# A change to a kernel

A Trainium2 kernel in Tile for eight cores. Each change is traced through the code before it is run; then its result is given, and at the end why.

## The inputs

From the reference program:

~~~python
D_MODEL = 1024
BATCH = 1
SEQ = 256
DEPTH = 2
POOL_WINDOWS = (2, 4, 8, 16)
POOL_GROUP_DIM = D_MODEL // 8
POOL_WIDTH = POOL_GROUP_DIM * len(POOL_WINDOWS)
ATTN_HEADS = 8
ATTN_HEAD_DIM = 64
ATTN_WIDTH = ATTN_HEADS * ATTN_HEAD_DIM
DILATED_BRANCHES = ((128, 1), (512, 4), (2048, 16))
ATTN_BLOCK = 128
EVEN_IN_WIDTH = POOL_WIDTH + 3 * ATTN_WIDTH
MIX_WIDTH = POOL_WIDTH + ATTN_WIDTH
SSM_EXPAND = 2
SSM_INNER = SSM_EXPAND * D_MODEL
SSM_HEAD_DIM = 64
SSM_HEADS = SSM_INNER // SSM_HEAD_DIM
SSM_GROUPS = 8
SSM_STATE = 128
SSM_CONV = 4
SSM_CHUNK = 128
SSM_CONV_DIM = SSM_INNER + 2 * SSM_GROUPS * SSM_STATE
SSM_IN_WIDTH = SSM_INNER + SSM_CONV_DIM + SSM_HEADS
PEER_HEADS = 8
PEER_N_KEYS = 128
PEER_N_EXPERTS = PEER_N_KEYS * PEER_N_KEYS
PEER_KEY_DIM = 256
PEER_HALF = PEER_KEY_DIM // 2
PEER_TOPK = 16
PEER_TOKEN_BLOCK = 128
PEER_V_SCALE = PEER_HEADS ** -0.5
N_EVEN = (DEPTH + 1) // 2
N_ODD = DEPTH // 2
EPS = 1e-6
~~~

The reference program's inputs, by name, type and shape, before any split over the cores:

~~~text
x: bfloat16 [1, 256, 1024]
attn_norm: bfloat16 [2, 1024]
ffn_norm: bfloat16 [2, 1024]
even_w_in: bfloat16 [1, 1024, 2048]
pool_w: bfloat16 [1, 4, 128, 128]
pool_scale: bfloat16 [1, 512]
q_gain: bfloat16 [1, 64]
k_gain: bfloat16 [1, 64]
even_w_out: bfloat16 [1, 1024, 1024]
ssm_w_in: bfloat16 [1, 1024, 6176]
conv_w: bfloat16 [1, 4, 4096]
conv_b: bfloat16 [1, 4096]
dt_bias: bfloat16 [1, 32]
a_log: bfloat16 [1, 32]
d_skip: bfloat16 [1, 32]
gate_gain: bfloat16 [1, 2048]
ssm_w_out: bfloat16 [1, 2048, 1024]
peer_w_q: bfloat16 [2, 1024, 2048]
peer_sub_keys: bfloat16 [2, 2, 128, 128]
peer_u: bfloat16 [2, 16384, 1024]
peer_v: bfloat16 [2, 16384, 1024]
~~~

## The kernel

This version passes the check below. Parts that the changes do not touch are left out, as marked.

~~~python
import numpy as np
import ml_dtypes
from concourse import mybir
import concourse.bass as bass
AX = ("core_a", "core_b", "hbm")
BF = mybir.dt.bfloat16
FH = mybir.dt.float16
F32 = mybir.dt.float32
I32 = mybir.dt.int32
OP = mybir.AluOpType
ACT = mybir.ActivationFunctionType
ALL = [list(range(8))]
EPS = 1e-6
ENGS = {mybir.EngineType.PE, mybir.EngineType.Activation, mybir.EngineType.DVE, mybir.EngineType.Pool, mybir.EngineType.SP}
DBG = None
def input_shard_spec():
    return {
        "pool_w": (None, ("core_a", "core_b"), "hbm", None),
        "pool_scale": (None, ("core_a", "core_b")),
        "dt_bias": (None, AX),
        "a_log": (None, AX),
        "d_skip": (None, AX),
# ... lines 23 to 28 left out
def _tables():
    q = np.arange(128)[:, None]
    k = np.arange(128)[None, :]
    bias = np.zeros((8, 128, 384), np.float32)
    for h in range(8):
        slope = 2.0 ** (-(h + 1))
        for b, (q0, k0) in enumerate(((0, 0), (128, 0), (128, 128))):
# ... lines 36 to 38 left out
            cnt += (d >= 0) & (d % 16 == 0)
            bias[h, :, b * 128:(b + 1) * 128] = np.where(cnt > 0, -slope * d + np.log(np.maximum(cnt, 1)), -1e30)
    pm = np.zeros((8, 128, 384), np.float16)
    for c in range(8):
# ... lines 43 to 61 left out
    ctab = np.concatenate([
        np.ascontiguousarray(cbf.astype(ml_dtypes.bfloat16)).reshape(128, -1).view(np.uint16),
        c16.reshape(128, -1).view(np.uint16),
        np.ascontiguousarray(ioi).view(np.uint16)], axis=1)
    htab = np.concatenate([bias.view(np.uint16), pm.view(np.uint16)], axis=2)
    return np.ascontiguousarray(ctab), np.ascontiguousarray(htab)
def kernel(tc, ins, outs):
    nc = tc.nc
    V, A, P, T, SP = nc.vector, nc.scalar, nc.gpsimd, nc.tensor, nc.sync
# ... lines 71 to 75 left out
    with ExitStack() as es:
# ... lines 77 to 80 left out
        def acc(shape=(128, 512), dt=F32):
            return psA.tile(list(shape), dt, name="acc", tag="acc")
        def mmt(shape=(128, 512), dt=F32):
            return psB.tile(list(shape), dt, name="mmt", tag="mmt")
# ... lines 85 to 88 left out
        rA = [pr.tile([128, 1024], FH, name=f"rA{i}") for i in range(4)]
        rH = [[pr.tile([128, 8, 128], FH, name=f"rH{i}{a}") for a in range(2)] for i in range(3)]
        rO = [pr.tile([128, 1024], BF, name=f"rO{i}") for i in range(2)]
        rI = [pr.tile([128, 48], FH, name=f"rI{i}") for i in range(4)]
        rG = [pr.tile([128, 8, 256], FH, name=f"rG{i}") for i in range(2)]
        shared = rA + rH[0] + rH[1] + rH[2] + rO + rI + rG
        cc = es.enter_context(tc.collective(replica_groups=ALL, shared_outs=[t[:] for t in shared], sems=40))
        semi = iter(cc.sems)
        trig = {}
        SYNC = mybir.DependencyInfo(mybir.DependencyClass.Sync, mybir.DependencyReason.DATA)
        def xfer(name, dst, src, **kw):
            s = next(semi)
            inc = cc.remote_dma_broadcast_einops(dst, src, remote_sem=s, **kw)
            trig[name] = cc.last_trigger
            cc.wait_inc(s, inc, acquire=[dst])
        def gate(dma, name):
            if name:
                t = trig[name] if isinstance(name, str) else name
                tc.add_manual_dep(dma.ins, getattr(t, "ins", t).name, SYNC, reason="dma turn")
        es.enter_context(tc.manual_schedule(engines=ENGS))
        def phase(name):
            cm = tc.sbuf_pool(name=name, bufs=1, reuse_waits="tile")
            return cm, cm.__enter__()
        m0cm, m0 = phase("m0")
        g3 = pw.tile([128, 3, 8], BF, name="g3")
        gA0 = m0.tile([128, 8], BF, name="gA0")
        ct = pw.tile([128, 384 + 768 + 256], mybir.dt.uint16, name="ct")
        idt = pw.tile([128, 128], mybir.dt.uint16, name="idt")
        xt = [m0.tile([128, 1024], BF, name=f"xt{a}") for a in range(2)]
# ... lines 118 to 120 left out
        A.dma_start(out=gA0[:], in_=ins["attn_norm"][0].rearrange("(p k) -> p k", k=8))
        A.preload_act_table_set("natural_log_exp_and_others")
        w0 = m0.tile([128, 8, 4, 64], BF, name="w0")
        w0src = ins["even_w_in"][0].rearrange("(p k) (s e) -> p (k s) e", k=8, s=4)
# ... lines 125 to 127 left out
        vrB = pw.tile([32, 128], BF, name="vrB")
# ... lines 129 to 142 left out
        ht = m0.tile([128, 1152], mybir.dt.uint16, name="ht")
# ... lines 144 to 146 left out
        pwt = m0.tile([64, 128], BF, name="pwt")
        SP.dma_start(out=pwt[:], in_=ins["pool_w"][0, 0])
        wo_g = m0.tile([128, 1024], BF, name="wo_g")
        SP.dma_start(out=wo_g[:], in_=ins["even_w_out"][0, bass.ds((pid // 2) * 128, 128), :])
        wo_h = m0.tile([128, 1024], BF, name="wo_h")
        SP.dma_start(out=wo_h[64:128, :], in_=ins["even_w_out"][0, bass.ds(pid * 64 + 512, 64), :])
        xo = m0.tile([32, 1024], BF, name="xo")
# ... lines 154 to 158 left out
        UT = {}
        VV = {}
        lands = {}
        def load_u(layer, j0, n, g, land=None, dve=True):
            t = None
            if land is not None:
                t = lands.get((layer, land))
                if t is None:
                    t = lands[layer, land] = puv.tile([128, 4, 1024], BF, name=f"v{land}", tag=f"v{land}")
            off = (j0 - 6) % 4 if layer == 0 else j0 % 4
            for i in range(0, n, 2):
                if land is None:
                    t = pu.tile([128, 2, 1024], BF, name="un", tag="un")
                o = off + i if land is not None else 0
                gi = g[i // 2] if isinstance(g, list) else g
                if dve:
                    src = ins["peer_u"][layer, (j0 + i) * 128:(j0 + i + 2) * 128].rearrange("(e p) (b c) -> b p e c", p=32, b=4)
                    for b in range(4):
                        gate(SP.dma_start(out=t[32 * b:32 * b + 32, o:o + 2].rearrange("p j (e c) -> p (j e) c", e=4), in_=src[b]), gi)
                else:
                    src = ins["peer_u"][layer].rearrange("(j p) d -> p j d", p=128)
                    gate(SP.dma_start(out=t[:, o:o + 2], in_=src[:, j0 + i:j0 + i + 2]), gi)
                for q in range(2):
                    u_tiles[layer, j0 + i + q] = (t, o + q)
        def load_v(layer, q, g):
            src = ins["peer_v"][layer].rearrange("(j p) d -> p j d", p=128)
            v_ = puv.tile([128, 4, 1024], BF, name=f"v{q}", tag=f"v{q}")
            gate(SP.dma_start(out=v_[:], in_=src[:, 4 * q:4 * q + 4]), g)
            VV[layer, q] = v_
        pend = []
        def fill_pe(layer, n):
            for _ in range(n):
# ... lines 191 to 194 left out
                if j % 4 == 0:
                    UT[layer, j // 4] = puv.tile([128, 4, 8, 128], BF, name=f"ut{j // 4}", tag=f"ut{j // 4}")
                pt = psT.tile([128, 8, 128], BF, name="pt", tag="pt")
# ... lines 198 to 203 left out
        def fill_dve(layer, n):
            for _ in range(n):
                j = u_next[layer]
                u_next[layer] += 1
                if j % 4 == 0:
                    UT[layer, j // 4] = puv.tile([128, 4, 8, 128], BF, name=f"ut{j // 4}", tag=f"ut{j // 4}")
                un, uj = u_tiles[layer, j]
                src = un[:, uj].bitcast(F32).rearrange("p (e i q) -> p q e i", e=4, q=4)
                V.transpose(UT[layer, j // 4][:, j % 4].rearrange("p k e -> p (k e)").bitcast(F32).rearrange("p (q e i) -> p q e i", q=4, e=4), src)
        def ut(layer, j, k):
            t = UT[layer, j // 4][:, j % 4]
            if (layer, j) in u_pe:
                return t[:, k]
            return t.rearrange("p k e -> p (k e)").rearrange("p (q e h) -> p q h e", q=4, h=2)[:, k // 2, k % 2]
        def fill_ev(eng):
            for e in eng:
                if not pend:
                    return
                dst, pt = pend.pop(0)
                if e == "A":
                    A.copy(dst, pt[:])
                else:
                    V.tensor_copy(dst, pt[:])
        def fill(layer, n, eng="AV"):
            for i in range(n):
                fill_pe(layer, 1)
                fill_ev(eng[i % len(eng)])
        wqs = [pw.tile([128, 8, 256], BF, name="wq0", tag="wq")]
        kr = pw.tile([128, 4, 128], BF, name="kr")
        SP.dma_start(out=wqs[0][:], in_=ins["peer_w_q"][0].rearrange("(p k) e -> p k e", k=8))
        SP.dma_start(out=kr[:], in_=ins["peer_sub_keys"].rearrange("l i k e -> k (l i) e"))
        load_u(0, 0, 6, "", dve=False)
        vr2 = pw.tile([32, 128], BF, name="vr2")
        V.memset(vr2[:], 0.0)
        wx = pw.tile([128, 8, 512], BF, name="wx")
        wz = pw.tile([128, 8, 260], BF, name="wz")
        wso = pw.tile([128, 2, 1024], BF, name="wso")
        hp = pw.tile([128, 3, 4], BF, name="hp")
        wsrc = ins["ssm_w_in"][0].rearrange("(p k) e -> p k e", k=8)
        def load_ssm_small():
            for i, nm in enumerate(("dt_bias", "a_log", "d_skip")):
                SP.dma_start(out=hp[:, i], in_=ins[nm][:, :].to_broadcast([128, 4]))
            for s in range(4):
                off = pid * 256 + s * 128 if s < 2 else pid * 128 + (2048 if s == 2 else 3072)
                SP.dma_start(out=vr2[4 * s:4 * s + 4, :], in_=ins["conv_w"][0, :, bass.ds(off, 128)])
                SP.dma_start(out=vr2[16 + s:17 + s, :], in_=ins["conv_b"][:, bass.ds(off, 128)])
            SP.dma_start(out=vr2[20:22, :], in_=ins["gate_gain"].rearrange("o (k p) -> (o k) p", p=128))
        def load_ssm_in(i, g):
            if i == 0:
                gate(SP.dma_start(out=wz[:, :, 256:260], in_=wsrc[:, :, bass.ds(pid * 4 + 6144, 4)]), g)
                gate(SP.dma_start(out=wx[:, :, 256:384], in_=wsrc[:, :, bass.ds(pid * 128 + 4096, 128)]), g)
            elif i == 1:
                gate(SP.dma_start(out=wx[:, :, 384:512], in_=wsrc[:, :, bass.ds(pid * 128 + 5120, 128)]), g)
            elif i == 2:
                gate(SP.dma_start(out=wx[:, :, 0:256], in_=wsrc[:, :, bass.ds(pid * 256 + 2048, 256)]), g)
            else:
                gate(SP.dma_start(out=wz[:, :, 0:256], in_=wsrc[:, :, bass.ds(pid * 256, 256)]), g)
        def load_wso(g):
            gate(SP.dma_start(out=wso[:], in_=ins["ssm_w_out"][0].rearrange("(c p) d -> p c d", p=128)), g)
        def load_wq1(g):
            wqs.append(pw.tile([128, 8, 256], BF, name="wq1", tag="wq"))
            gate(SP.dma_start(out=wqs[1][:], in_=ins["peer_w_q"][1].rearrange("(p k) e -> p k e", k=8)), g)
        wz0 = m0.tile([128, 512], BF, name="wz0")
        V.memset(wz0[:], 0.0)
        def warm(n, late=False):
            wps = acc()
            for _ in range(n):
                T.matmul(wps[:], ones16 if late else wz0[:, 0:128], c16[:, 0:4].rearrange("p c f -> p (c f)") if late else wz0[:], start=True, stop=True)
        warm(7)
        epsc = pw.tile([128, 1], F32, name="epsc")
        V.memset(epsc[:], EPS)
        ssq = m0.tile([128, 2], F32, name="ssq")
        junk = m0.tile([128, 1024], BF, name="junk")
        xg = m0.tile([128, 2, 8, 128], FH, name="xg")
        rx = m0.tile([128, 2], F32, name="rx")
        kk = m0.tile([128, 2, 64], F32, name="kk")
        lnx = m0.tile([128, 2], F32, name="lnx")
        gAf = m0.tile([128, 8], F32, name="gAf")
# ... lines 282 to 284 left out
        for a in range(2):
            xv_ = xt[a][:].rearrange("p (f k) -> p k f", k=8)
            for q in range(2):
                pt = (mmt if a == 0 else acc)((128, 4, 128), BF)
                for k in range(4):
                    T.transpose(pt[:, k], xv_[:, q * 4 + k], identb)
                if a == 1 and q == 1:
                    for k in range(4):
                        A.activation(xg[:, a, 4 + k], pt[:, k], ACT.Copy, scale=gAf[:, 4 + k:5 + k])
                else:
                    V.tensor_tensor(xg[:, a, q * 4:q * 4 + 4], pt[:], gAf[:, q * 4:q * 4 + 4].unsqueeze(2).to_broadcast([128, 4, 128]), op=OP.mult)
        A.activation(lnx[:], ssq[:], ACT.Ln, scale=1.0 / 1024, bias=epsc[:])
        A.activation(rx[:], lnx[:], ACT.Exp, scale=-0.5)
        av = m0.tile([128, 2, 2, 64], FH, name="av")
        qkn = m0.tile([128, 2, 2, 64], FH, name="qkn")
        sq2 = m0.tile([128, 4], F32, name="sq2")
        lq = m0.tile([128, 4], F32, name="lq")
        rq = m0.tile([128, 4], F32, name="rq")
        rqx = m0.tile([128, 4], F32, name="rqx")
        junk2 = m0.tile([128, 64], BF, name="junk2")
        junk3 = m0.tile([128, 64], BF, name="junk3")
        vt = pw.tile([128, 32], F32, name="vt")
        gq = pw.tile([64, 1], F32, name="gq")
# ... lines 308 to 320 left out
        pwT = m0.tile([128, 64], FH, name="pwT")
        wcat = m0.tile([128, 1024], FH, name="wcat")
        P.tensor_copy(wcat[64:128, :], wo_h[64:128, :])
        qT = m0.tile([64, 256], FH, name="qT")
        kT = m0.tile([64, 256], FH, name="kT")
        for a in range(2):
            A.activation(junk2[:], prj[a][:, 1], ACT.Square, scale=rx[:, a:a + 1], accum_out=sq2[:, a * 2:a * 2 + 1])
            V.tensor_scalar_mul(kk[:, a], prj[a][:, 2], rx[:, a:a + 1])
            V.scalar_tensor_tensor(junk3[:], kk[:, a], 1.0, kk[:, a], op0=OP.mult, op1=OP.mult,
                                   accum_out=sq2[:, a * 2 + 1:a * 2 + 2])
        A.activation(lq[:], sq2[:], ACT.Ln, scale=1.0 / 64, bias=epsc[:])
        A.activation(rq[:], lq[:], ACT.Exp, scale=-0.5)
        V.tensor_copy(vt[:], vtb_ps[:])
# ... lines 334 to 338 left out
        warm(2)
        T.matmul(wps2[0][:], pwT[:], wo_g[:, 0:512], start=True, stop=True)
        A.copy(wcat[0:64, 0:512], wps2[0][:])
        for a in range(2):
            V.tensor_tensor(qkn[:, a], prj[a][:, 1:3], rqx[:, 2 * a:2 * a + 2].unsqueeze(2).to_broadcast([128, 2, 64]), op=OP.mult)
            for i in range(2):
                T.transpose(pqk[:, i, a * 128:(a + 1) * 128], qkn[:, a, i], ident)
        T.matmul(wps2[1][:], pwT[:], wo_g[:, 512:1024], start=True, stop=True)
        V.tensor_scalar_mul(qT[:], pqk[:, 0], gq[:, 0:1])
        A.copy(kT[:], pqk[:, 1])
# ... lines 349 to 351 left out
        sc = [acc((128, 128)), acc((128, 256))]
        T.matmul(sc[0][:], qT[:, 0:128], kT[:, 0:128], start=True, stop=True)
        T.matmul(sc[1][:], qT[:, 128:256], kT[:], start=True, stop=True)
        catp = acc((128, 256))
        T.matmul(catp[0:64, :], av[:, 0, 0], pm[:, 0:256], start=True, stop=False)
        T.matmul(catp[0:64, 128:256], av[:, 1, 0], pm[:, 256:384], start=False, stop=True)
        warm(2)
        sb = [m0.tile([128, 128], F32, name="sb0"), m0.tile([128, 256], F32, name="sb1")]
        mx = m0.tile([128, 2], F32, name="mx")
        nmx = m0.tile([128, 2], F32, name="nmx")
        pr_t = [m0.tile([128, 128], FH, name="pr0"), m0.tile([128, 256], FH, name="pr1")]
        lsum = m0.tile([128, 2], F32, name="lsum")
        rl = m0.tile([128, 2], F32, name="rl")
        dg = m0.tile([128, 2, 128], FH, name="dg")
        pTp = [acc((128, 128)), acc((128, 256))]
        pT = [m0.tile([128, 128], FH, name="pT0"), m0.tile([128, 256], FH, name="pT1")]
        catT = [m0.tile([128, 128], FH, name=f"catT{a}") for a in range(2)]
        def soft_max(a):
            V.tensor_reduce(mx[:, a:a + 1], sb[a][:], axis=mybir.AxisListType.X, op=OP.max)
            V.tensor_scalar_mul(nmx[:, a:a + 1], mx[:, a:a + 1], -1.0)
            A.activation(pr_t[a][:], sb[a][:], ACT.Exp, bias=nmx[:, a:a + 1], accum_out=lsum[:, a:a + 1])
        def soft_norm(a):
            V.reciprocal(rl[:, a:a + 1], lsum[:, a:a + 1])
            V.tensor_scalar_mul(dg[:, a], ident, rl[:, a:a + 1])
            for b in range(a + 1):
                T.matmul(pTp[a][:, b * 128:(b + 1) * 128], pr_t[a][:, b * 128:(b + 1) * 128], dg[:, a], start=True, stop=True)
            A.copy(pT[a][:], pTp[a][:])
        def soft_out(a):
            for b in range(a + 1):
                T.matmul(catp[64:128, a * 128:(a + 1) * 128], av[:, b, 1], pT[a][:, b * 128:(b + 1) * 128], start=(b == 0), stop=(b == a))
            V.tensor_copy(catT[a][:], catp[:, a * 128:(a + 1) * 128])
        kTs = pw.tile([128, 4, 128], BF, name="kTs")
        V.tensor_tensor(sb[0][:], sc[0][:], bias_t[:, 0:128], op=OP.add)
        V.tensor_reduce(mx[:, 0:1], sb[0][:], axis=mybir.AxisListType.X, op=OP.max)
        V.tensor_scalar_mul(nmx[:, 0:1], mx[:, 0:1], -1.0)
        A.activation(pr_t[0][:], sb[0][:], ACT.Exp, bias=nmx[:, 0:1], accum_out=lsum[:, 0:1])
        A.copy(wcat[0:64, 512:1024], wps2[1][:])
        V.tensor_tensor(sb[1][:], sc[1][:], bias_t[:, 128:384], op=OP.add)
# ... lines 390 to 396 left out
        V.tensor_scalar_mul(dg[:, 0], ident, rl[:, 0:1])
        A.activation(pr_t[1][:], sb[1][:], ACT.Exp, bias=nmx[:, 1:2], accum_out=lsum[:, 1:2])
        T.matmul(pTp[0][:], pr_t[0][:], dg[:, 0], start=True, stop=True)
        A.copy(pT[0][:], pTp[0][:])
        warm(1)
        V.reciprocal(rl[:, 1:2], lsum[:, 1:2])
        V.tensor_scalar_mul(dg[:, 1], ident, rl[:, 1:2])
        def cat(a):
            for b in range(a + 1):
                T.matmul(catp[64:128, a * 128:(a + 1) * 128], av[:, b, 1], pT[a][:, b * 128:(b + 1) * 128], start=(b == 0), stop=(b == a))
        cat(0)
        V.tensor_copy(catT[0][:], catp[:, 0:128])
        for b in range(2):
            T.matmul(pTp[1][:, b * 128:(b + 1) * 128], pr_t[1][:, b * 128:(b + 1) * 128], dg[:, 1], start=True, stop=True)
        A.copy(pT[1][:], pTp[1][:])
        A.copy(kTs[:], kps[:])
        def send_half(name, ps2, rcv):
            sn = pn.tile([128, 1024], FH, name="sn", tag="sn")
            V.tensor_copy(sn[:, 0:512], ps2[0][:])
            A.copy(sn[:, 512:1024], ps2[1][:])
            xfer(name, rcv[:], sn[:], rearrange="R (S i) f -> S (R i) f")
        gn = pw.tile([128, 3, 8], F32, name="gn")
        h = [pw.tile([128, 8, 16], F32, name=f"h{a}") for a in range(2)]
        fill_pe(0, 1)
        for a in range(2):
            ps2 = [acc(), acc()]
            for hf in range(2):
                mm_half = T.matmul(ps2[hf][:], catT[a][:], wcat[:, hf * 512:(hf + 1) * 512], start=True, stop=True)
            if a == 0:
                cat(1)
# ... lines 427 to 430 left out
                fill_pe(0, 1)
            send_half(f"mix0{a}", ps2, rA[a])
            if a == 0:
                V.tensor_copy(catT[1][:], catp[:, 128:256])
        load_u(0, 6, 2, mm_half, land=0, dve=False)
        V.tensor_copy(gn[:], g3[:])
        for a in range(2):
# ... lines 438 to 441 left out
        def reduce_half(a, rcv):
            ps = mmt((128, 8, 16))
            rv = rcv[:].rearrange("t (p k) -> t k p", k=8)
            for k in range(8):
                T.matmul(ps[:, k], rv[:, k], sel, start=True, stop=True)
            V.tensor_tensor(h[a][:], ps[:], h[a][:], op=OP.add)
        def rsqrt_g(*jobs):
            w = [[pn.tile([128, n], dt, name=f"{nm}{n}") for nm, dt in (("nv", F32), ("nyi", I32), ("ntt", F32))] for _, _, n, _ in jobs]
            for (v, yi, tt), (dst, ssum, n, scale) in zip(w, jobs):
                V.tensor_scalar(v[:], ssum, scale, EPS, op0=OP.mult, op1=OP.add)
            yield
            for v, yi, tt in w:
                V.tensor_scalar(yi[:], v[:].bitcast(I32), -0.5, float(0x5F3759DF), op0=OP.mult, op1=OP.add)
            yield
            for it in range(2):
                for v, yi, tt in w:
                    V.tensor_tensor(tt[:], yi[:].bitcast(F32), yi[:].bitcast(F32), op=OP.mult)
                yield
                for v, yi, tt in w:
                    V.scalar_tensor_tensor(tt[:], tt[:], -0.5, v[:], op0=OP.mult, op1=OP.mult)
                yield
                for (v, yi, tt), (dst, ssum, n, scale) in zip(w, jobs):
                    V.scalar_tensor_tensor(dst if it == 1 else yi[:].bitcast(F32), tt[:], 1.5, yi[:].bitcast(F32), op0=OP.add, op1=OP.mult)
                yield
        def rsqrt_dve(*jobs):
            list(rsqrt_g(*jobs))
        def rn_a(a, rcv, goff):
            reduce_half(a, rcv)
            sq = pn.tile([128, 8, 16], BF, name="sq")
            A.activation(sq[:], h[a][:], ACT.Square)
            g = gn[:, goff]
            hg = pn.tile([128, 8, 16], F32, name="hg")
            V.tensor_tensor(hg[:], h[a][:], g.unsqueeze(2).to_broadcast([128, 8, 16]), op=OP.mult)
            return sq, hg
        def rn_ss(st):
            sq, hg = st
            ps = mmt((128, 16))
            for k in range(8):
                T.matmul(ps[:], onesb, sq[:, k], start=(k == 0), stop=(k == 7))
            rr = pn.tile([128, 16], F32, name="rr")
            return rr, ps
        def rn_gather(name, hg, rr, dst):
            hn = pn.tile([128, 8, 16], FH, name="hn")
            trig["e" + name] = V.tensor_tensor(hn[:], hg[:], rr[:].unsqueeze(1).to_broadcast([128, 8, 16]), op=OP.mult)
            xfer(name, dst[:], hn[:].rearrange("p k t -> p (k t)"), repeat="R p f -> S p R f")
        def rn_b(name, st, dst, newton=False):
            rr, ps = rn_ss(st)
            if newton:
                rsqrt_dve((rr[:], ps[:], 16, 1.0 / 1024))
            else:
                lr = pn.tile([128, 16], F32, name="lr")
                A.activation(lr[:], ps[:], ACT.Ln, scale=1.0 / 1024, bias=epsc[:])
                A.activation(rr[:], lr[:], ACT.Exp, scale=-0.5)
            rn_gather(name, st[1], rr, dst)
        def evr(t):
            return t[:].rearrange("p r (k i) -> p k r i", k=8)
        act = {}
        def front_q(layer, a, eng="V"):
            ev = evr(rH[0 if layer == 0 else 2][a])
            qTs = pk_.tile([128, 2, 128], FH, name=f"qTs{a}", tag=f"qTs{a}")
            ps = mmt((128, 2, 8, 16))
            for hf in range(2):
                for k in range(8):
                    T.matmul(ps[:, hf], wqs[layer][:, k, hf * 128:(hf + 1) * 128], ev[:, k], start=(k == 0), stop=(k == 7))
            A.copy(qTs[:, 0], ps[:, 0].rearrange("p r i -> p (r i)"))
            (A.copy if eng == "A" else V.tensor_copy)(qTs[:, 1], ps[:, 1].rearrange("p r i -> p (r i)"))
            return qTs
        def front_s(layer, qTs):
            s_ps = acc((128, 2, 128))
            for hf in range(2):
                T.matmul(s_ps[:, hf], qTs[:, hf], kTs[:, layer * 2 + hf], start=True, stop=True)
            return s_ps
        def pt_tile(shape, dt, name):
            return pk_.tile(shape, dt, name=name, tag=name)
# ... lines 516 to 599 left out
        def run(g, upto=None, n=None):
            for x in g:
                if x and x == upto:
                    return
                if n is not None:
                    n -= 1
                    if n <= 0:
                        return
        def send_idx(layer, a, sidx):
            ip = mmt((16, 3, 128), FH)
            for q in range(3):
                T.transpose(ip[:, q], topk_out[sidx][:, q], ident)
            si = pt_tile([16, 8, 3, 16], FH, f"si{a}")
            V.tensor_copy(si[:].rearrange("k s q i -> k q s i"), ip[:].rearrange("k q (s i) -> k q s i", s=8))
            xfer(f"idx{layer}{a}", rI[layer * 2 + a][:], si[:].rearrange("k s q i -> k s (q i)"), rearrange="R k S f -> S (R k) f")
        def act_group(layer, a, g):
            list(act_gen(layer, a, g))
        def act_gen(layer, a, g):
            if a not in act:
                act[a] = pk_.tile([128, 16, 128], FH, name=f"act{a}", tag=f"act{a}")
            ev = evr(rH[0 if layer == 0 else 2][a])
            ps = acc((128, 4, 128))
            for jj in range(4):
                if jj == 2:
                    yield
                for k in range(8):
                    T.matmul(ps[:, jj].rearrange("p (r i) -> p r i", r=8), ut(layer, 4 * g + jj, k),
                             ev[:, k], start=(k == 0), stop=(k == 7))
            A.activation(act[a][:, 4 * g:4 * g + 4], ps[:], ACT.Gelu)
            yield
        def onehots_g(layer, a, out):
            idx = rI[layer * 2 + a][:].rearrange("p (q g u) -> p q g u", q=3, u=2)
            oh1 = pk_.tile([128, 8, 128, 2], FH, name="oh1", tag="oh1")
            oh2 = pk_.tile([128, 8, 128, 2], FH, name="oh2", tag="oh2")
            gs = pk_.tile([128, 8, 16, 16], FH, name=f"gs{a}", tag=f"gs{a}")
            out += [oh1, oh2, gs]
            for gh in range(2):
                sl = slice(4 * gh, 4 * gh + 4)
                iob = io2.unsqueeze(1).to_broadcast([128, 4, 128, 2])
                def bc(q):
                    return idx[:, q, sl].unsqueeze(2).to_broadcast([128, 4, 128, 2])
                V.tensor_tensor(oh2[:, sl], iob, bc(1), op=OP.is_equal)
                yield
                V.tensor_tensor(oh1[:, sl], iob, bc(0), op=OP.is_equal)
                yield
                V.tensor_tensor(oh1[:, sl], oh1[:, sl], bc(2), op=OP.mult)
                yield "half"
        def onehots(layer, a):
            out = []
            list(onehots_g(layer, a, out))
            return out
        def gate_mm(ohs, q, eng):
            oh1, oh2, gs = ohs
            ps = mmt((128, 4, 128))
            for t in range(4):
                tt = q * 4 + t
                T.matmul(ps[:, t], oh2[:, tt // 2, :, tt % 2], oh1[:, tt // 2, :, tt % 2], start=True, stop=True)
            dst = gs[:, :, :, q * 4:q * 4 + 4].rearrange("p s j t -> p (s j) t")
            if eng == "A":
                A.copy(dst, ps[:].rearrange("p t e -> p e t"))
            else:
                V.tensor_copy(dst, ps[:].rearrange("p t e -> p e t"))
        def send_gates(layer, a, ohs):
            xfer(f"gate{layer}{a}", rG[a][:], ohs[2][:].rearrange("p s j t -> p s (j t)"), rearrange="R p S f -> S p R f")
        def apply_gates(a):
            gv = rG[a][:].rearrange("p r (j t) -> p j r t", j=16)
            for j0, n in ((12, 4), (0, 4), (4, 8)):
                av_ = act[a][:, j0:j0 + n].rearrange("p j (r t) -> p j r t", r=8)
                V.tensor_tensor(av_, av_, gv[:, j0:j0 + n], op=OP.mult)
        VORD = [12, 13, 14, 15, 0, 1, 2, 3, 4, 5, 6, 7, 8, 9, 10, 11]
        def experts(layer, a, hf, js, st):
            if hf not in st:
                st[hf] = acc()
            for j in [VORD[i] for i in js]:
                T.matmul(st[hf][:], act[a][:, j], VV[layer, j // 4][:, j % 4, hf * 512:(hf + 1) * 512],
                         start=(j == VORD[0]), stop=(j == VORD[15]))
        def send_experts(layer, a, hf, st):
            sn = pn.tile([128, 512], FH, name="snv", tag="snv")
            trig[f"e{layer}{a}{hf}"] = V.tensor_copy(sn[:, 0:256], st[hf][:, 0:256])
            A.copy(sn[:, 256:512], st[hf][:, 256:512])
            xfer(f"ffn{layer}{a}{hf}", rA[2 + a][:, hf * 512:(hf + 1) * 512], sn[:], rearrange="R (S i) f -> S (R i) f")
        r0 = rn_a(0, rA[0], 0)
        fill_ev("V")
        warm(2, True)
        fill_pe(0, 1)
        rr0, ps0 = rn_ss(r0)
        lr = pn.tile([128, 16], F32, name="lr")
        A.activation(lr[:], ps0[:], ACT.Ln, scale=1.0 / 1024, bias=epsc[:])
        A.activation(rr0[:], lr[:], ACT.Exp, scale=-0.5)
        r1 = rn_a(1, rA[1], 0)
        rn_gather("ag00", r0[1], rr0, rH[0][0])
        fill_pe(0, 1)
        fill_ev("V")
        warm(1, True)
        rn_b("ag01", r1, rH[0][1])
        warm(2, True)
        fill_pe(0, 1)
        fill_ev("VV")
        warm(1, True)
        load_u(0, 8, 2, "ag01", dve=False)
        load_u(0, 10, 4, "ag01")
        load_u(0, 14, 2, "ag01", land=2)
        load_v(0, 3, "ag01")
        A.preload_act_table_set("gelu_and_others")
        fill(0, 1, "V")
        q0 = front_q(0, 0, "A")
# ... lines 706 to 711 left out
        ag = act_gen(0, 0, 0)
        next(ag)
        s1 = front_s(0, q1)
        g1 = topk_g(s1, "b")
        run(g0, "cand")
        fill(0, 1, "A")
        next(ag)
        run(g1, n=4)
        run(g0)
# ... lines 721 to 725 left out
        act_group(0, 1, 0)
        fill_dve(0, 2)
        o0 = []
        og = onehots_g(0, 0, o0)
        for _ in range(6):
# ... lines 731 to 733 left out
        act_group(0, 1, 1)
        load_v(0, 0, "idx00")
        load_v(0, 1, "idx00")
        act_group(0, 0, 2)
        gate_mm(o0, 0, "A")
        gate_mm(o0, 1, "A")
        ag = act_gen(0, 1, 2)
        next(ag)
        send_idx(0, 1, "b")
        gate_mm(o0, 2, "A")
        gate_mm(o0, 3, "A")
        send_gates(0, 0, o0)
        next(ag)
        fill_dve(0, 4)
        o1 = []
        og = onehots_g(0, 1, o1)
        run(og, "half")
        load_v(0, 2, "gate00")
        load_ssm_small()
        load_u(1, 0, 4, "gate00")
        act_group(0, 0, 3)
        act_group(0, 1, 3)
        A.preload_act_table_set("exp_and_others")
        apply_gates(0)
        run(og)
        st = {}
        experts(0, 0, 0, range(2), st)
        gate_mm(o1, 0, "A")
        gate_mm(o1, 1, "A")
        experts(0, 0, 0, range(2, 6), st)
        gate_mm(o1, 2, "A")
        gate_mm(o1, 3, "A")
        send_gates(0, 1, o1)
        load_ssm_in(0, "gate01")
        experts(0, 0, 0, range(6, 16), st)
        apply_gates(1)
        send_experts(0, 0, 0, st)
        fill_dve(1, 4)
        load_ssm_in(1, "e000")
        experts(0, 0, 1, range(16), st)
        send_experts(0, 0, 1, st)
        load_ssm_in(2, "e001")
        load_u(1, 4, 2, "e001")
        vt2_ps = mmt((128, 32), BF)
        T.transpose(vt2_ps[:], vr2[:], identb[0:32, 0:32])
        vt2 = pw.tile([128, 32], F32, name="vt2")
        V.tensor_copy(vt2[:], vt2_ps[:])
        hpf = pw.tile([128, 3, 4], F32, name="hpf")
        V.tensor_copy(hpf[:], hp[:])
        dcol = pw.tile([128, 2], F32, name="dcol")
        for hh in range(4):
            V.tensor_scalar_mul(dcol[(hh % 2) * 64:(hh % 2) * 64 + 64, hh // 2:hh // 2 + 1], hpf[(hh % 2) * 64:(hh % 2) * 64 + 64, 2, hh:hh + 1], 0.5)
        an = pw.tile([128, 4], F32, name="an")
        A.activation(an[:], hpf[:, 1], ACT.Exp)
        id4 = pw.tile([4, 4], F32, name="id4")
        V.tensor_copy(id4[:], identb[0:4, 0:4])
        m1cm, m1 = phase("m1")
        cdiag = m1.tile([128, 20, 128], BF, name="cdiag")
        def make_cdiag(lo, hi):
            for i in range(lo, hi):
                P.tensor_scalar(cdiag[:, i], identb, vt2[:, i:i + 1], 1.0, op0=OP.mult, op1=OP.mult)
        make_cdiag(0, 10)
        xp = m1.tile([128, 4, 260], FH, name="xp")
        V.memset(xp[:, :, 0:3], 0.0)
        xc = m1.tile([128, 4, 256], FH, name="xc")
        st = {}
        experts(0, 1, 0, range(16), st)
        send_experts(0, 1, 0, st)
        make_cdiag(10, 20)
        r0 = rn_a(0, rA[2], 2)
        experts(0, 1, 1, range(4), st)
        rn_b("ag10", r0, rH[1][0], newton=True)
        load_ssm_in(3, "eag10")
        experts(0, 1, 1, range(4, 16), st)
        send_experts(0, 1, 1, st)
        fill_dve(1, 2)
        load_u(1, 6, 2, "e011")
        S = [{}, {}]
        def flat(ps):
            return ps[:].rearrange("p c r i -> p c (r i)")
        def silu2(name, src):
            e = m1.tile([128, 2, 128], F32, name=name, tag=name[:2])
            A.activation(e[:], src, ACT.Tanh, scale=0.5)
            return e
        def aux(shape, dt=F32):
            return psT.tile(list(shape), dt, name="pt", tag="pt")
        def conv(a, c0):
            cv = aux((128, 2, 128))
            o = a * 128
            for c in range(c0, c0 + 2):
                for j in range(4):
                    T.matmul(cv[:, c - c0], cdiag[:, c * 4 + j], xp[:, c, j + o:j + o + 128], start=(j == 0), stop=False)
                T.matmul(cv[:, c - c0], cdiag[:, 16 + c], ones16, start=False, stop=True)
            return cv
        def proj(a, w, c0):
            ev = evr(rH[1][a])
            ps = acc((128, 2, 8, 16))
            for c in range(2):
                for k in range(8):
                    T.matmul(ps[:, c], w[:, k, (c0 + c) * 128:(c0 + c + 1) * 128], ev[:, k], start=(k == 0), stop=(k == 7))
            return ps
        def ssm_bc(a):
            ev = evr(rH[1][a])
            o = a * 128
            s_ = S[a]
            dps = mmt((4, 8, 16))
            for k in range(8):
                T.matmul(dps[:], wz[:, k, 256:260], ev[:, k], start=(k == 0), stop=(k == 7))
            bc_ps = proj(a, wx, 2)
            dts = m1.tile([4, 128], F32, name=f"dts{a}")
            V.tensor_copy(dts[:], dps[:].rearrange("p r i -> p (r i)"))
            V.tensor_copy(xp[:, 2:4, 3 + o:131 + o], flat(bc_ps))
            dtp = mmt((128, 4))
            T.transpose(dtp[:], dts[:], id4[:])
            dtr = m1.tile([128, 4], F32, name=f"dtr{a}")
            V.tensor_tensor(dtr[:], dtp[:], hpf[:, 0], op=OP.add)
            ab = m1.tile([128, 4], F32, name=f"ab{a}")
            V.scalar_tensor_tensor(ab[:], dtr[:], -1.0, dtr[:], op0=OP.mult, op1=OP.max)
            A.activation(ab[:], ab[:], ACT.Exp, scale=-1.0)
            s_.update(dtr=dtr, ab=ab)
        def ssm_ln(a):
            u = S[a]["ab"]
            y = m1.tile([128, 4], F32, name=f"ly{a}")
            e = m1.tile([128, 4], F32, name=f"le{a}")
            S[a]["ab"] = y
            V.tensor_scalar(e[:], u[:], -0.30685, 1.0, op0=OP.mult, op1=OP.add)
            V.tensor_tensor(y[:], e[:], u[:], op=OP.mult)
            for _ in range(2):
                A.activation(e[:], y[:], ACT.Exp, scale=-1.0)
                yield
                V.scalar_tensor_tensor(e[:], u[:], 1.0, e[:], op0=OP.add, op1=OP.mult)
                V.scalar_tensor_tensor(y[:], e[:], -1.0, y[:], op0=OP.add, op1=OP.add)
            yield
        def ssm_dt(a):
            s_ = S[a]
            dt_t = m1.tile([128, 4], F32, name=f"dt_t{a}")
            V.scalar_tensor_tensor(dt_t[:], s_["dtr"][:], 0.0, s_["ab"][:], op0=OP.max, op1=OP.add)
            ndA = m1.tile([128, 4], FH, name=f"ndA{a}")
            V.tensor_tensor(ndA[:], dt_t[:], an[:], op=OP.mult)
            dA = m1.tile([128, 4], FH, name=f"dA{a}")
            V.tensor_scalar_mul(dA[:], ndA[:], -1.0)
            s_.update(dt=dt_t, dA=dA, ndA=ndA)
        def ssm_x(a):
            o = a * 128
            x_ps = proj(a, wx, 0)
            V.tensor_copy(xp[:, 0:2, 3 + o:131 + o], flat(x_ps))
        def ssm_z(a):
            S[a]["z"] = proj(a, wz, 0)
        def ssm_conv(a, c0):
            o = a * 128
            cv = conv(a, c0)
            sg = silu2(f"e{'x' if c0 == 0 else 'b'}{a}", cv[:])
            V.scalar_tensor_tensor(xc[:, c0:c0 + 2, o:o + 128], sg[:], 1.0, cv[:], op0=OP.add, op1=OP.mult)
        def ssm_dec(a):
            s_ = S[a]
            dec = m1.tile([128, 4, a + 1, 128], FH, name=f"dec{a}")
            for s in range(a, -1, -1):
                d_ps = acc((128, 4, 128))
                for hh in range(4):
                    b1 = s_["dA"][:, hh:hh + 1].to_broadcast([128, 128])
                    if s < a:
                        b0 = S[0]["dA"][:, hh:hh + 1].to_broadcast([128, 128])
                        T.matmul(d_ps[:, hh], b0, ones16, start=(hh == 0), stop=False)
                    T.matmul(d_ps[:, hh], b1, tri, start=(s == a and hh == 0), stop=False)
                T.matmul(d_ps[:], tri, S[s]["ndA"][:].unsqueeze(2).to_broadcast([128, 4, 128]), start=False, stop=(s < a))
                if s == a:
                    T.matmul(d_ps[:], identb, maskneg.unsqueeze(1).to_broadcast([128, 4, 128]), start=False, stop=True)
                A.activation(dec[:, :, s], d_ps[:], ACT.Exp)
            s_["dec"] = dec
        def ssm_zg(a):
            s_ = S[a]
            s_["zt"] = silu2(f"ez{a}", flat(s_["z"]))
        def ssm_zm(a):
            s_ = S[a]
            zg = s_["zg"] = s_["zt"]
            V.scalar_tensor_tensor(zg[:], zg[:], 1.0, flat(s_["z"]), op0=OP.add, op1=OP.mult)
        def ssm_mid(a):
            s_ = S[a]
            o = a * 128
            cb_ps = mmt((128, a + 1, 128))
            for s in range(a + 1):
                T.matmul(cb_ps[:, s], xc[:, 2, s * 128:(s + 1) * 128], xc[:, 3, o:o + 128], start=True, stop=True)
            xT_ps = mmt((128, 4, 64), FH)
            for c in range(2):
                T.transpose(xT_ps[:, 2 * c:2 * c + 2].rearrange("p h e -> p (h e)"), xc[:, c, o:o + 128], ident)
            dec = s_["dec"]
            cb = m1.tile([128, (a + 1) * 128], FH, name=f"cb{a}")
            V.tensor_scalar_mul(cb[:], cb_ps[:].rearrange("p s l -> p (s l)"), 0.25)
            xdt = m1.tile([128, 4, 64], FH, name=f"xdt{a}")
            V.scalar_tensor_tensor(xdt[:], xT_ps[:], 0.5, s_["dt"][:].unsqueeze(2).to_broadcast([128, 4, 64]), op0=OP.mult, op1=OP.mult)
            s_["xdt"] = xdt
            df = dec[:].rearrange("p h s l -> p h (s l)")
            V.tensor_tensor(df, df, cb[:].unsqueeze(1).to_broadcast([128, 4, (a + 1) * 128]), op=OP.mult)
        def ssm_y(a):
            s_ = S[a]
            y_ps = acc((128, 2, 128))
            for hh in range(4):
                yh = y_ps[(hh % 2) * 64:(hh % 2) * 64 + 64, hh // 2]
                for s in range(a + 1):
                    T.matmul(yh, S[s]["xdt"][:, hh], s_["dec"][:, hh, s], start=(s == 0), stop=(s == a))
            s_["y"] = y_ps
        def ssm_gate(a):
            s_ = S[a]
            o = a * 128
            y_ps = s_["y"]
            y1 = m1.tile([128, 2, 128], F32, name=f"y1{a}")
            ysq = m1.tile([128, 2, 128], BF, name=f"ysq{a}")
            for c in range(2):
                V.scalar_tensor_tensor(y1[:, c], xc[:, c, o:o + 128], dcol[:, c:c + 1], y_ps[:, c], op0=OP.mult, op1=OP.add)
            V.scalar_tensor_tensor(y1[:], y1[:], 0.5, s_["zg"][:], op0=OP.mult, op1=OP.mult)
            s_.update(y1=y1, ysq=ysq)
        def ssm_sq(a):
            s_ = S[a]
            A.activation(s_["ysq"][:], s_["y1"][:], ACT.Square)
        def ssm_yt(a):
            s_ = S[a]
            yT = s_["yT"] = m1.tile([128, 2, 128], FH, name=f"yT{a}")
            for c in range(2):
                V.tensor_scalar_mul(yT[:, c], s_["y1"][:, c], vt2[:, 20 + c:21 + c])
        def ssm_ss(a):
            s_ = S[a]
            ss_ps = mmt((128, 1))
            for c in range(2):
                T.matmul(ss_ps[:], s_["ysq"][:, c], onesb[:, 0:1], start=(c == 0), stop=(c == 1))
            ry = s_["ry"] = m1.tile([128, 1], F32, name=f"ry{a}")
            return ry[:], ss_ps[:], 1, 1.0 / 256
        def ssm_out(a):
            s_ = S[a]
            yT, ry = s_["yT"], s_["ry"]
            ps2 = [acc(), acc()]
            for hf in range(2):
                for c in range(2):
                    T.matmul(ps2[hf][:], yT[:, c], wso[:, c, hf * 512:(hf + 1) * 512], start=(c == 0), stop=(c == 1))
            s_["o"] = ps2
        def ssm_send(a):
            ry, ps2 = S[a]["ry"], S[a]["o"]
            sn = pn.tile([128, 1024], FH, name="sn", tag="sn")
            V.tensor_scalar_mul(sn[:, 0:512], ps2[0][:], ry[:])
            A.activation(sn[:, 512:1024], ps2[1][:], ACT.Copy, scale=ry[:])
            xfer(f"mix1{a}", rA[a][:], sn[:], rearrange="R (S i) f -> S (R i) f")
        ssm_bc(0)
        r1 = rn_a(1, rA[3], 2)
        ssm_x(0)
        ln0 = ssm_ln(0)
        next(ln0)
        ssm_conv(0, 2)
        rr1, rps = rn_ss(r1)
        nw = rsqrt_g((rr1[:], rps[:], 16, 1.0 / 1024))
        for _ in range(4):
            next(nw)
        next(ln0)
        ssm_z(0)
        for _ in nw:
            pass
        rn_gather("ag11", r1[1], rr1, rH[1][1])
        next(ln0)
        ssm_dt(0)
        load_wso("eag11")
        load_u(1, 8, 2, "eag11")
        load_wq1("eag11")
        ssm_conv(0, 0)
        ssm_dec(0)
        ssm_zg(0)
        ssm_mid(0)
        fill_dve(1, 2)
        load_u(1, 10, 2, "ag11")
        load_u(1, 12, 4, "ag11", land=3)
        ssm_zm(0)
        ssm_bc(1)
        ln1 = ssm_ln(1)
        next(ln1)
        ssm_y(0)
        ssm_gate(0)
        ssm_x(1)
        next(ln1)
        ssm_sq(0)
        ssm_yt(0)
        ssm_conv(1, 2)
        next(ln1)
        ssm_dt(1)
        nw = rsqrt_g(ssm_ss(0))
        for _ in range(4):
            next(nw)
        ssm_z(1)
        ssm_out(0)
        ssm_conv(1, 0)
        for _ in nw:
            pass
        ssm_send(0)
        ssm_dec(1)
        ssm_zg(1)
        ssm_mid(1)
        A.preload_act_table_set("gelu_and_others")
        ssm_y(1)
        ssm_zm(1)
        ssm_gate(1)
        fill_dve(1, 1)
        ssm_sq(1)
        r0 = rn_a(0, rA[0], 1)
        ssm_yt(1)
        rr0, rps = rn_ss(r0)
        rsqrt_dve((rr0[:], rps[:], 16, 1.0 / 1024), ssm_ss(1))
        rn_gather("ag20", r0[1], rr0, rH[2][0])
        load_v(1, 0, "ag20")
        fill_dve(1, 1)
        ssm_out(1)
        ssm_send(1)
        fill_dve(1, 4)
        m1cm.__exit__(None, None, None)
        act.clear()
        load_v(1, 1, "mix11")
        q0 = front_q(1, 0, "A")
        r1 = rn_a(1, rA[1], 1)
        s0 = front_s(1, q0)
        g0 = topk_g(s0, "a")
        run(g0, n=3)
        ag = act_gen(1, 0, 0)
        next(ag)
        rr1, rps = rn_ss(r1)
        next(ag)
        for _ in rsqrt_g((rr1[:], rps[:], 16, 1.0 / 1024)):
            run(g0, n=1)
        rn_gather("ag21", r1[1], rr1, rH[2][1])
        load_v(1, 2, "ag21")
        run(g0, "cand")
        act_group(1, 0, 1)
        fill_dve(1, 1)
        run(g0)
        act_group(1, 0, 2)
        q1 = front_q(1, 1, "A")
        fill_dve(1, 1)
        ag = act_gen(1, 0, 3)
        next(ag)
        send_idx(1, 0, "a")
        load_v(1, 3, "idx10")
        s1 = front_s(1, q1)
        next(ag)
        g1 = topk_g(s1, "b")
        run(g1, n=4)
        act_group(1, 1, 0)
        act_group(1, 1, 1)
        o0 = []
        og = onehots_g(1, 0, o0)
        run(og, n=2)
        for _ in range(4):
# ... lines 1079 to 1087 left out
        ag = act_gen(1, 1, 3)
        next(ag)
        send_idx(1, 1, "b")
        next(ag)
        apply_gates(0)
        o1 = onehots(1, 1)
# ... lines 1094 to 1105 left out
        def final_begin(a):
            hi = pn.tile([128, 8, 16], BF, name="hhi")
            V.tensor_copy(hi[:], h[a][:])
            lo = pn.tile([128, 8, 16], BF, name="hlo")
            V.tensor_tensor(lo[:], h[a][:], hi[:], op=OP.subtract)
            return hi, lo
        def final_sum(a, hf, hl):
            ps = acc((16, 512))
            pv = ps[:].rearrange("t (p k) -> t k p", k=8)
            for k in range(8):
                T.matmul(pv[:, k], hl[0][:, k], identb[:, 64 * hf:64 * hf + 64], start=(k == 0), stop=False)
                T.matmul(pv[:, k], hl[1][:, k], identb[:, 64 * hf:64 * hf + 64], start=False, stop=False)
            T.matmul(ps[:], sel, rA[2 + a][:, hf * 512:(hf + 1) * 512], start=False, stop=True)
            return ps
        def final_send(a, ps2):
            ob = pn.tile([16, 1024], BF, name="ob")
            V.tensor_copy(ob[:, 0:512], ps2[0][:])
            A.copy(ob[:, 512:1024], ps2[1][:])
            xfer(f"out{a}", rO[a][:], ob[:], repeat="R p f -> S (R p) f")
            SP.dma_start(out=out[0, a * 128:(a + 1) * 128], in_=rO[a][:])
# ... lines 1126 to 1134 left out
~~~

## The check

Each version is built for the chip and then run in the instruction-level simulator with its race detector on. The run must end, and the outputs must be finite and agree with the reference within bounds. A version can fail by a data race, a semaphore race, a deadlock, NaN or inf, wrong values, a read of memory that it has not written, or a refusal by the build. The simulator fills memory that was never written with NaN and refuses most reads of bytes that still belong to an earlier tile. Tile gives a tile its slot at its first write; tiles of one tag take their slots in the order in which the code first writes them, while other ready work may be reordered; a deadlock over slots is found when the kernel is built.

## Change 1, to the kernel above

~~~diff
--- before.py
+++ after.py
@@ -753,7 +753,7 @@
         load_u(1, 0, 4, "gate00")
         act_group(0, 0, 3)
         act_group(0, 1, 3)
-        A.preload_act_table_set("exp_and_others")
+        A.preload_act_table_set("natural_log_exp_and_others")
         apply_gates(0)
         run(og)
         st = {}
@@ -802,11 +802,11 @@
         make_cdiag(10, 20)
         r0 = rn_a(0, rA[2], 2)
         experts(0, 1, 1, range(4), st)
-        rn_b("ag10", r0, rH[1][0], newton=True)
+        rn_b("ag10", r0, rH[1][0])
         load_ssm_in(3, "eag10")
         experts(0, 1, 1, range(4, 16), st)
         send_experts(0, 1, 1, st)
-        fill_dve(1, 2)
+        load_wso("e011")
         load_u(1, 6, 2, "e011")
         S = [{}, {}]
         def flat(ps):
@@ -832,17 +832,16 @@
                 for k in range(8):
                     T.matmul(ps[:, c], w[:, k, (c0 + c) * 128:(c0 + c + 1) * 128], ev[:, k], start=(k == 0), stop=(k == 7))
             return ps
-        def ssm_bc(a):
+        def ssm_raw(a):
             ev = evr(rH[1][a])
-            o = a * 128
-            s_ = S[a]
             dps = mmt((4, 8, 16))
             for k in range(8):
                 T.matmul(dps[:], wz[:, k, 256:260], ev[:, k], start=(k == 0), stop=(k == 7))
-            bc_ps = proj(a, wx, 2)
             dts = m1.tile([4, 128], F32, name=f"dts{a}")
             V.tensor_copy(dts[:], dps[:].rearrange("p r i -> p (r i)"))
-            V.tensor_copy(xp[:, 2:4, 3 + o:131 + o], flat(bc_ps))
+            S[a]["dts"] = dts
+        def ssm_raw2(a):
+            dts = S[a]["dts"]
             dtp = mmt((128, 4))
             T.transpose(dtp[:], dts[:], id4[:])
             dtr = m1.tile([128, 4], F32, name=f"dtr{a}")
@@ -850,7 +849,14 @@
             ab = m1.tile([128, 4], F32, name=f"ab{a}")
             V.scalar_tensor_tensor(ab[:], dtr[:], -1.0, dtr[:], op0=OP.mult, op1=OP.max)
             A.activation(ab[:], ab[:], ACT.Exp, scale=-1.0)
-            s_.update(dtr=dtr, ab=ab)
+            if a == 0:
+                A.activation(ab[:], ab[:], ACT.Ln, bias=1.0)
+            S[a].update(dtr=dtr, ab=ab)
+        def ssm_bc(a):
+            S[a]["bc"] = proj(a, wx, 2)
+        def ssm_xp(a, c0, key):
+            o = a * 128
+            V.tensor_copy(xp[:, c0:c0 + 2, 3 + o:131 + o], flat(S[a][key]))
         def ssm_ln(a):
             u = S[a]["ab"]
             y = m1.tile([128, 4], F32, name=f"ly{a}")
@@ -874,15 +880,15 @@
             V.tensor_scalar_mul(dA[:], ndA[:], -1.0)
             s_.update(dt=dt_t, dA=dA, ndA=ndA)
         def ssm_x(a):
-            o = a * 128
-            x_ps = proj(a, wx, 0)
-            V.tensor_copy(xp[:, 0:2, 3 + o:131 + o], flat(x_ps))
+            S[a]["x"] = proj(a, wx, 0)
         def ssm_z(a):
             S[a]["z"] = proj(a, wz, 0)
         def ssm_conv(a, c0):
+            cv = conv(a, c0)
+            S[a][c0] = cv, silu2(f"e{'x' if c0 == 0 else 'b'}{a}", cv[:])
+        def ssm_cv(a, c0):
             o = a * 128
-            cv = conv(a, c0)
-            sg = silu2(f"e{'x' if c0 == 0 else 'b'}{a}", cv[:])
+            cv, sg = S[a][c0]
             V.scalar_tensor_tensor(xc[:, c0:c0 + 2, o:o + 128], sg[:], 1.0, cv[:], op0=OP.add, op1=OP.mult)
         def ssm_dec(a):
             s_ = S[a]
@@ -916,6 +922,10 @@
             xT_ps = mmt((128, 4, 64), FH)
             for c in range(2):
                 T.transpose(xT_ps[:, 2 * c:2 * c + 2].rearrange("p h e -> p (h e)"), xc[:, c, o:o + 128], ident)
+            s_.update(cb=cb_ps, xT=xT_ps)
+        def ssm_mid2(a):
+            s_ = S[a]
+            cb_ps, xT_ps = s_["cb"], s_["xT"]
             dec = s_["dec"]
             cb = m1.tile([128, (a + 1) * 128], FH, name=f"cb{a}")
             V.tensor_scalar_mul(cb[:], cb_ps[:].rearrange("p s l -> p (s l)"), 0.25)
@@ -971,71 +981,88 @@
             V.tensor_scalar_mul(sn[:, 0:512], ps2[0][:], ry[:])
             A.activation(sn[:, 512:1024], ps2[1][:], ACT.Copy, scale=ry[:])
             xfer(f"mix1{a}", rA[a][:], sn[:], rearrange="R (S i) f -> S (R i) f")
+        ssm_raw(0)
         ssm_bc(0)
+        ssm_raw2(0)
+        A.preload_act_table_set("exp_and_others")
+        ssm_dt(0)
+        ssm_xp(0, 2, "bc")
+        ssm_x(0)
+        ssm_xp(0, 0, "x")
         r1 = rn_a(1, rA[3], 2)
-        ssm_x(0)
-        ln0 = ssm_ln(0)
-        next(ln0)
         ssm_conv(0, 2)
+        ssm_conv(0, 0)
         rr1, rps = rn_ss(r1)
+        ssm_dec(0)
+        ssm_cv(0, 2)
         nw = rsqrt_g((rr1[:], rps[:], 16, 1.0 / 1024))
         for _ in range(4):
             next(nw)
-        next(ln0)
-        ssm_z(0)
+        ssm_cv(0, 0)
+        ssm_mid(0)
         for _ in nw:
             pass
         rn_gather("ag11", r1[1], rr1, rH[1][1])
-        next(ln0)
-        ssm_dt(0)
-        load_wso("eag11")
         load_u(1, 8, 2, "eag11")
         load_wq1("eag11")
-        ssm_conv(0, 0)
-        ssm_dec(0)
+        load_u(1, 12, 4, "ag11", land=3)
+        ssm_z(0)
         ssm_zg(0)
-        ssm_mid(0)
-        fill_dve(1, 2)
-        load_u(1, 10, 2, "ag11")
-        load_u(1, 12, 4, "ag11", land=3)
+        ssm_mid2(0)
+        fill_dve(1, 1)
+        ssm_y(0)
         ssm_zm(0)
-        ssm_bc(1)
-        ln1 = ssm_ln(1)
-        next(ln1)
-        ssm_y(0)
         ssm_gate(0)
-        ssm_x(1)
-        next(ln1)
         ssm_sq(0)
         ssm_yt(0)
-        ssm_conv(1, 2)
+        ssm_raw(1)
+        ssm_bc(1)
+        ssm_raw2(1)
+        ln1 = ssm_ln(1)
+        nw = rsqrt_g(ssm_ss(0))
+        next(nw)
+        next(nw)
         next(ln1)
-        ssm_dt(1)
-        nw = rsqrt_g(ssm_ss(0))
-        for _ in range(4):
-            next(nw)
-        ssm_z(1)
+        next(nw)
+        next(nw)
+        ssm_xp(1, 2, "bc")
         ssm_out(0)
-        ssm_conv(1, 0)
         for _ in nw:
             pass
         ssm_send(0)
+        ssm_x(1)
+        ssm_conv(1, 2)
+        next(ln1)
+        fill_dve(1, 1)
+        load_u(1, 10, 2, "mix10")
+        ssm_xp(1, 0, "x")
+        next(ln1)
+        ssm_cv(1, 2)
+        ssm_dt(1)
+        ssm_z(1)
+        ssm_conv(1, 0)
+        r0 = rn_a(0, rA[0], 1)
         ssm_dec(1)
+        ssm_cv(1, 0)
+        rr0, rps = rn_ss(r0)
         ssm_zg(1)
         ssm_mid(1)
+        nw = rsqrt_g((rr0[:], rps[:], 16, 1.0 / 1024))
+        for _ in range(4):
+            next(nw)
+        ssm_mid2(1)
+        for _ in nw:
+            pass
+        rn_gather("ag20", r0[1], rr0, rH[2][0])
         A.preload_act_table_set("gelu_and_others")
+        load_v(1, 0, "ag20")
         ssm_y(1)
         ssm_zm(1)
         ssm_gate(1)
-        fill_dve(1, 1)
         ssm_sq(1)
-        r0 = rn_a(0, rA[0], 1)
         ssm_yt(1)
-        rr0, rps = rn_ss(r0)
-        rsqrt_dve((rr0[:], rps[:], 16, 1.0 / 1024), ssm_ss(1))
-        rn_gather("ag20", r0[1], rr0, rH[2][0])
-        load_v(1, 0, "ag20")
-        fill_dve(1, 1)
+        fill_dve(1, 2)
+        rsqrt_dve(ssm_ss(1))
         ssm_out(1)
         ssm_send(1)
         fill_dve(1, 4)
@@ -1057,11 +1084,11 @@
         load_v(1, 2, "ag21")
         run(g0, "cand")
         act_group(1, 0, 1)
-        fill_dve(1, 1)
+        fill_dve(1, 2)
         run(g0)
         act_group(1, 0, 2)
         q1 = front_q(1, 1, "A")
-        fill_dve(1, 1)
+        fill_dve(1, 2)
         ag = act_gen(1, 0, 3)
         next(ag)
         send_idx(1, 0, "a")
~~~

### Trace

1. Hunks in order.
 - Preload before `apply_gates(0)` becomes `natural_log_exp_and_others`.
 - `rn_b("ag10", ...)` loses `newton=True`: Ln/Exp on ACT, pn tiles `lr`, `rr`.
 - A `fill_dve(1, 2)` is dropped; `load_wso("e011")` moves up.
 - `ssm_bc` splits into `ssm_raw`, `ssm_raw2`, `ssm_bc`, `ssm_xp`. For a=0 an in-place Ln with `bias=1.0` is added.
 - `ssm_x` only projects; `ssm_conv` splits off `ssm_cv`; `ssm_mid` splits off `ssm_mid2`.
 - The main sequence is reordered, touching tags acc, mmt, pt, un, v3 and the gates.
 - Two later `fill_dve(1, 1)` become `fill_dve(1, 2)`.

2. Fill counts. Old layer 1: 4+2+2+1+1+4+1+1 = 16. New: 4, 1, 1, 2, 4, 2, 2 = 16, with running totals 4, 5, 6, 8, 12, 14, 16. `act_group(1,0,1)` needs j 4 to 7 and sees 12 done. `act_group(1,0,2)` needs 8 to 11 and sees 14. `act_gen(1,0,3)` needs 12 to 15 and follows the last fill. Every `ut` tile is written before it is read.

3. Source tiles for the fills. Un tiles are A(j0-1), B(2-3), C(4-5), D(6-7), E(8-9), F(10-11); j12-15 are in v3. The pu depth is in a left-out line. Could SP stick on a slot? At depth 3, D waits for A and E for B, both freed by the first four transposes. F waits for C, freed at j5 by the second single fill, traced before `load_u(1, 10, 2, "mix10")`. At depth 2, E would wait for j5. Between, VectorE needs `wso` (queued on SP before E), `wz`, `wx` and transfers, not E. A cycle needs VectorE to need an SP load queued behind the blocked one before j5; none is printed. F is read first at j10, in `fill_dve(1, 4)`, after its load is traced.

4. Tag v3. Writers in order: `load_v(0, 3)`, the landing for j12-15, `load_v(1, 3, "idx10")`. The landing now precedes F in SP order, but they have different tags. `VV[0,3]` is last read by `experts(0,1,1,...)`, traced earlier, so the slot can free. Fills 12 to 15 all come before `load_v(1, 3)`.

5. Gate names. "e011" is set in `send_experts(0, 1, 1, st)`, just above `load_wso`. "eag11" and "ag11" are set by `rn_gather("ag11")` above their three uses. "mix10" is set by `ssm_send(0)` above its load; "ag20" by the moved `rn_gather` above `load_v(1, 0)`. "eag10" still comes from `rn_gather` inside `rn_b`. No KeyError. `wso` has one writer, and its first reader `ssm_out(0)` is later.

6. Names in S. `ssm_raw` sets "dts" before `ssm_raw2`; `ssm_bc` sets "bc" before `ssm_xp(a, 2, "bc")`; `ssm_x` sets "x" before `ssm_xp(a, 0, "x")`. Integer keys 0 and 2 come from `ssm_conv` and are read by `ssm_cv`. "cb" and "xT" precede `ssm_mid2`, as does "dec". "dt" is set by `ssm_dt` before `ssm_mid2`. "zg" is set by `ssm_zm` before `ssm_gate` for both a.

7. Softplus. For a=0, `ab` becomes exp(-|x|), then Ln(1·ab + 1), so `ssm_dt(0)` adds max(x,0)+log1p, the quantity the removed iteration approached. Is a bias of 1.0 legal? The Trainium skill's ScalarE page lets scale and bias be immediates. For a=1, `ssm_ln(1)` has three yields, and `next(ln1)` occurs three times: after the second `next(nw)`, after `ssm_conv(1, 2)`, and before `ssm_cv(1, 2)`. `S[1]["ab"] = y` happens on the first, the last update of `y` on the third, and `ssm_dt(1)` follows.

8. Tables. On ACT: the natural-log set covers `an` Exp, `rn_b` Ln/Exp and the new Exp/Ln. Then `exp_and_others` covers Tanh and Exp for everything through `ssm_dec(1)` and `ssm_zg(1)`. The gelu preload follows; only Square, which the passing version also ran there, and copies come before Gelu. The skill's activation page lists exp and ln together in the first set and exp and tanh in the second.

9. Convolution bytes. `conv(0, c0)` reads columns 0 to 130: 0-2 are memset, 3-130 are written by `ssm_xp(0, ...)` for both halves beforehand. `conv(1, c0)` reads 128 to 258; 128-130 come from a=0 and 131-258 from `ssm_xp(1, ...)`, traced before each conv. `xc` halves 0 and 2 are both written by `ssm_cv` before `ssm_mid(a)`.

10. PSUM tag pt. cv(0,2) and cv(0,0) are now open together. If one slot existed, PE's second conv would wait for `ssm_cv(0, 2)`; VectorE reaches that after `rn_a(1)`, whose matmuls precede both convs on PE. No loop. The SBUF tags "ex", "eb", "ez" are reused for a=1 only after `ssm_cv(0, ...)` and `ssm_gate(0)` read them.

11. Tag mmt. Near a=1 `rn_ss(r0)` opens rps, then `ssm_mid(1)` opens cb and xT before `rsqrt_g` reads rps: three open. With two slots the xT transposes wait for VectorE's first `nw` op. Does VectorE reach it? Before it stand `ssm_cv(1, 0)` and `rn_a`'s ops, fed by PE work ahead of `ssm_mid(1)` and by ACT Tanh/Square. It does not need cb or xT, which are read in `ssm_mid2(1)` afterwards. No cycle. For a=0, `rps` is read before `ssm_mid(0)`, and cb, xT close in `ssm_mid2(0)` before `ssm_raw(1)`.

12. Tag acc. z(0) and y(0) close at `ssm_zm(0)` and `ssm_gate(0)` before bc(1) is read; bc(1) closes at `ssm_xp(1, 2, "bc")` before the two `ssm_out(0)` tiles are emptied; x(1) follows `ssm_send(0)`. z(1) stays open over `ssm_dec(1)`, whose d_ps closes at each Exp on ACT. At any waiting point the releasing reader lies earlier on its own queue than anything needing the waiter.

13. Transfers. The order remains ag10, ffn011, ag11, mix10, ag20, mix11, one semaphore each from `semi`, equal on every core. `rn_a(0, rA[0], 1)` now precedes `ssm_send(1)`; it needs only mix10, which each core sends earlier, and `acquire=[dst]` orders the read. `rA[0]` was last read in layer 0 before ag00, and mix10 is sent only after work that consumed ag11, so peers have passed that read.

14. rsqrt temporaries. The n=16 and n=1 tiles have different names; `nw` for ss(0) finishes before the next 16-wide job. `rsqrt_dve(ssm_ss(1))` finishes before `ssm_send(1)` reads `ry`.

15. Weighing. No count, name, first read or slot order breaks on the printed lines; the pool depths are unseen, but steps 3, 10, 11 and 12 need no depth that the earlier uses lack. The riskiest new access is the xT transposes in `ssm_mid(1)` with rps still open; it is closed by `rsqrt_g`'s first `V.tensor_scalar(v[:], ssum, ...)`, which VectorE reaches without xT. The forecast is a pass.

Verdict before the run: it passes the check (chance of passing: 82 in 100).

### Result

The version passed the check.

## Why change 1 passed

A near version read memory that it had not written, or went out of bounds:

~~~text
concourse.bass_interp.WorkerFailure: Worker process crashed during simulation: 1 (exit code 1), 2 (exit code 1), 4 (exit code 1), 5 (exit code 1), 6 (exit code 1), 8 (exit code 1)
Worker 1 raised RuntimeError: Attempt to read data for sbuf tensor ut3_2017 (id: 277) accessed memory that's potentially conflicting with
- ut3_1032 (line 209, id: 157)
(The other workers' errors are in this exception's `raised`, and on stderr.)
~~~

From that version to this one:

~~~diff
--- before.py
+++ after.py
@@ -1085,9 +1085,9 @@
         run(g0, "cand")
         act_group(1, 0, 1)
-        fill_dve(1, 1)
+        fill_dve(1, 2)
         run(g0)
         act_group(1, 0, 2)
         q1 = front_q(1, 1, "A")
-        fill_dve(1, 1)
+        fill_dve(1, 2)
         ag = act_gen(1, 0, 3)
         next(ag)
~~~

The easiest place to break was the count of layer 1 transposes. `fill_dve` advances `u_next` once per slice and creates a fresh `UT[layer, j // 4]` at every fourth j, so each slice must be filled before `act_gen` reads it through `ut(layer, 4 * g + jj, k)`. The change drops one `fill_dve(1, 2)` and rearranges the rest. The printed calls before `act_group(1, 0, 1)` sum to 4+1+1+2+4 = 12. With the two late calls at 2 the totals are 14 and 16, and `act_gen(1, 0, 3)`, which reads j 12 to 15, finds all four slices written.

In the near version the late calls were `fill_dve(1, 1)`, giving 13 and 14. The new `ut3` tile then had slices 12 and 13 only, while slices 14 and 15 of its slot still held layer 0's transposes. The message says exactly that: reading `ut3_2017` touched bytes potentially conflicting with `ut3_1032`, the earlier tile of that tag. The first such read is likely the second `next(ag)` of that generator, since it yields at `jj == 2`. The deciding rule is the checker's refusal of a read of bytes that still belong to an earlier tile, stated in the check and shown by the message.

The trace in hindsight. The forecast was right. Step 2 decided it: its totals 4, 5, 6, 8, 12, 14, 16 recount correctly, and it places each `act_group` against them. The "now" in step 13 is loose: `rn_a(0, rA[0], 1)` already preceded `ssm_send(1)` before the change, and what moved is its place ahead of `ssm_dec(1)`. Step 15 ranked the xT transposes as the riskiest access, whereas the near version broke on the count that step 2 had closed. Steps 3, 10, 11 and 12 rested on pool depths set in left-out lines; the pass settles that no slot deadlock arises at the real depths, and that the new Ln and the earlier `rn_a(0, rA[0], 1)` satisfy the simulator's check. It settles nothing about the chip, where this was not run.

To carry over. When a change moves or drops counted calls such as `fill_dve` that advance a shared index, re-add the running total at each reader of the tile being filled, not only the final sum, because a reused slot still holds the earlier tile's slices.
